# A change to a kernel

A Trainium2 kernel in Tile. Each change is traced through the code before it is run; then its result is given, and at the end why.

## The inputs

From the reference program:

~~~python
D_MODEL = 1024
BATCH = 1
SEQ = 1024
DEPTH = 1
PLE_DIM = 256
SB_HEADS = 8
SB_HEAD_DIM = 64
SB_WIDTH = SB_HEADS * SB_HEAD_DIM
SB_BLOCK = 128
ML_HEADS = 4
ML_HEAD_DIM = 128
ML_WIDTH = ML_HEADS * ML_HEAD_DIM
ML_CHUNK = 128
CONV_WIDTH = 4
PEER_HEADS = 8
PEER_KEYS = 128
PEER_EXPERTS = PEER_KEYS * PEER_KEYS
PEER_QDIM = 256
PEER_HALF = PEER_QDIM // 2
PEER_TOPK = 16
PEER_BLOCK = 128
ALPHA = (2.0 * DEPTH) ** 0.25
BETA = (8.0 * DEPTH) ** -0.25
LN_EPS = 1e-5
IN_SIZES = (SB_WIDTH, SB_WIDTH, SB_WIDTH, ML_WIDTH, ML_WIDTH, ML_WIDTH, ML_WIDTH, ML_HEADS, ML_HEADS, D_MODEL, D_MODEL)
IN_WIDTH = sum(IN_SIZES)
kernel_name = 'hybrid_stickbreak_mlstm_peer_deepnorm'
_first_inputs = setup_inputs
~~~

The reference program's inputs, by name, type and shape:

~~~text
x: float32 [1, 1024, 1024]
p: float32 [1, 1, 1024, 256]
ln0_g: float32 [1024]
ln0_b: float32 [1024]
w_in: float32 [1, 1024, 5640]
b_igate: float32 [1, 4]
b_fgate: float32 [1, 4]
conv_w: float32 [1, 4, 1024]
conv_b: float32 [1, 1024]
w_branch_sb: float32 [1, 512, 1024]
w_branch_ml: float32 [1, 512, 1024]
w_out: float32 [1, 1024, 1024]
ln1_g: float32 [1, 1024]
ln1_b: float32 [1, 1024]
peer_wq: float32 [1, 1024, 2048]
peer_k1: float32 [1, 128, 128]
peer_k2: float32 [1, 128, 128]
peer_u: float32 [1, 16384, 1024]
peer_v: float32 [1, 16384, 1024]
w_ple_gate: float32 [1, 1024, 1024]
w_ple: float32 [1, 256, 1024]
ln2_g: float32 [1, 1024]
ln2_b: float32 [1, 1024]
~~~

## The kernel

This version passes the check below. Parts that the changes do not touch are left out, as marked.

~~~python
import math
from contextlib import ExitStack
from itertools import chain
import concourse.bass as bass
import concourse.tile as tile
from concourse import mybir
from concourse._compat import with_exitstack
from concourse.masks import make_identity
F32 = mybir.dt.float32
F32R = mybir.dt.float32r
U32 = mybir.dt.uint32
U16 = mybir.dt.uint16
AF = mybir.ActivationFunctionType
OP = mybir.AluOpType
AX = mybir.AxisListType
D = 1024
S = 1024
P = 128
NTB = S // P
NH = 8
NM = 4
NE = 16384
ALPHA = 2.0 ** 0.25
LN_EPS = 1e-5
NEG = -(2.0 ** 100)
LOW = -3.0e38
ROW_US = 1.15
CD = 20
ED = 1
K = 6
ORDER = [(0, 1), (2, 3, 4)]
NC4 = 4
NR4 = 2
NC2 = 7
NCS = 7
RANKS = [(0, 0, 1, 16), (16, 1, 2, 8), (24, 2, 3, 5), (29, 3, 4, 4), (33, 4, 5, 3), (36, 5, 8, 2), (42, 8, 16, 1)]
NC50 = 50
STEP = 32768.0
def _classes():
    r, to = [], 0
    for lo in range(0, 16, 4):
        blocks = []
        for a0 in range(lo + 4):
            b0, b1 = lo // (a0 + 1), (lo + 4) // (a0 + 1)
            if b0 == b1:
                continue
            of, first, _, nb = [x for x in RANKS if x[1] <= a0 < x[2]][0]
            if blocks and blocks[-1][3] == a0 and blocks[-1][4:6] == (b0, b1) and blocks[-1][6] == (nb, first):
                blocks[-1] = blocks[-1][:3] + (a0 + 1,) + blocks[-1][4:]
            else:
                blocks.append((to, of + (a0 - first) * nb + b0, a0, a0 + 1, b0, b1, (nb, first)))
            to += b1 - b0
        r.append((blocks, to))
    return r
CLASSES = _classes()
BLOCKS = [(0, 1), (2, 3, 4), (5, 6, 7)]
DENSE = (3, 4, 7)
OFF = (0, 256, 0)
HOTS = "DAAD"
RATES = {"mix": 1.0, "branch": 1.0, "keys": 1.0, "choose": 1.0, "last": 1.0, "dense": 1.0}
FAST = {0}
FASTQ = {0}
SLOTS = 5
W = 384
TABLES = {AF.Exp: "natural_log_exp_and_others", AF.Ln: "natural_log_exp_and_others",
          AF.Sigmoid: "sigmoid_and_others", AF.Gelu: "gelu_and_others"}
class Merge:
    def __init__(self, *gens):
        self.live = [[0.0, i, g] for i, g in enumerate(gens)]
    def __iter__(self):
        now = 0.0
        while self.live:
            e = min(self.live, key=lambda x: x[:2])
            try:
                e[0] += next(e[2])
            except StopIteration:
                self.live.remove(e)
                continue
            t = min(x[0] for x in self.live)
            yield max(0.0, t - now)
            now = max(now, t)
class Stream:
    def __init__(self, load, split, ahead):
        self.items, self.load, self.split, self.ahead = [], load, split, ahead
        self.n, self.raw, self.out = 0, [], []
    def get(self, ap):
        assert self.items[self.n][0] is ap
        while len(self.out) < len(self.items) and len(self.out) <= self.n + 1:
            while len(self.raw) < len(self.items) and len(self.raw) <= self.n + self.ahead:
                self.raw.append(self.load(self.items[len(self.raw)][0]))
            i = len(self.out)
            self.out.append(self.split(self.raw[i]) if self.items[i][1] else [self.raw[i]])
        self.n += 1
        return self.out[self.n - 1]
@with_exitstack
def body(ctx: ExitStack, tc: tile.TileContext, a, out):
    nc = tc.nc
    sb = ctx.enter_context(tc.tile_pool(name="sb", bufs=1))
    ps = ctx.enter_context(tc.tile_pool(name="ps", bufs=1, space=bass.MemoryType.PSUM))
    dr = ctx.enter_context(tc.tile_pool(name="dr", bufs=1, space=bass.MemoryType.DRAM))
    vec, pe, pool, dma = nc.vector, nc.tensor, nc.gpsimd, nc.sync
    def order(after, before, kind=mybir.DependencyClass.NoSync):
        tc.add_manual_dep(after.ins, before.ins.name,
                          mybir.DependencyInfo(kind, mybir.DependencyReason.DATA), reason="order")
    class Chain:
        def __init__(self, depth):
            self.depth, self.past, self.gate = depth, [], None
        def __getattr__(self, op):
            def f(*args, **kw):
                x = getattr(vec, op)(*args, **kw)
                if self.gate:
                    order(x, self.gate, mybir.DependencyClass.Sync)
                self.past.append(x)
                if len(self.past) > self.depth:
                    order(x, self.past.pop(0), mybir.DependencyClass.Sync)
                return x
            return f
    class Act:
        table = load = None
        used = []
        def activation(self, o, i, f, **kw):
            want = TABLES.get(f)
            if want and want != self.table:
                self.load, self.table = nc.scalar.preload_act_table_set(want), want
                for x in self.used:
                    order(self.load, x)
                self.used = []
            x = nc.scalar.activation(o, i, f, **kw)
            if want:
                order(x, self.load)
                self.used.append(x)
        def loose(self, o, i, f):
            x = nc.scalar.activation(o, i, f)
            if self.table not in (None, TABLES[f]):
                order(nc.scalar.preload_act_table_set(self.table), x)
        def copy(self, o, i):
            nc.scalar.activation(o, i, AF.Copy)
    act = Act()
    def T(shape, dt, tag, bufs=1):
        return sb.tile(shape, dt, name=tag, tag=tag, bufs=bufs)
    def PT(tag, shape=(P, 512)):
        return ps.tile(list(shape), F32, name=tag, tag=tag, bufs={"g": 4, "z": 2, "m": 2}[tag])
    def c6(name, shape=(P, 4, W), dt=F32):
        return sb.tile(list(shape), dt, name=name, tag="c6", bufs=8)
    def c4(name, shape=(P, D)):
        return sb.tile(list(shape), F32, name=name, tag="c4", bufs=NC4)
    def r4(name):
        return sb.tile([P, D], F32, name=name, tag="r4", bufs=NR4)
    def c2(name, shape=(P, 512), dt=F32):
        return sb.tile(list(shape), dt, name=name, tag="c2", bufs=NC2)
    def csel(name, shape=(P, 512)):
        return sb.tile(list(shape), F32, name=name, tag="cs", bufs=NCS)
    first = [c4("xt") for _ in BLOCKS[0]]
    for j, xt in enumerate(first):
        dma.dma_start(xt, a["x"][j * P:(j + 1) * P, :])
    ident = T([P, P], F32, "ident")
    make_identity(nc, ident)
    identr = T([P, P], F32R, "identr")
    vec.tensor_copy(identr, ident)
    nident = T([P, P], F32, "nident")
    vec.tensor_scalar(nident, ident, -1.0, None, op0=OP.mult)
    qz = T([P, 2, 2, P], F32, "qz")
    vec.memset(qz, 0.0)
    alf = T([P, P], F32, "alf")
    vec.tensor_scalar(alf, ident, ALPHA, None, op0=OP.mult)
    zero = c2("zero")
    vec.memset(zero, 0.0)
    zrow = T([36, P], F32, "zrow")
    vec.memset(zrow, 0.0)
    ones4 = zrow[0:NM]
    vec.memset(ones4, 1.0)
    tmp = c2("tmp")
    pool.affine_select(tmp[:, :P], zero[:, :P], pattern=[[-1, P]], compare_op=OP.is_gt, fill=NEG, base=0,
                       channel_multiplier=1)
    maskz = T([P, P], F32R, "maskz")
    vec.tensor_copy(maskz, tmp[:, :P])
    tmp = c2("tmp")
    pool.affine_select(tmp[:, :P], zero[:, :P], pattern=[[1, P]], compare_op=OP.is_ge, fill=NEG, base=0,
                       channel_multiplier=-1)
# ... lines 180 to 182 left out
    for blocks, _ in CLASSES:
        for to, src, a0, a1, b0, b1, (nb, _) in blocks:
            pool.iota(posn[:, to:to + (a1 - a0) * (b1 - b0)], pattern=[[nb, a1 - a0], [1, b1 - b0]], base=src,
                      channel_multiplier=0, allow_small_or_imprecise_dtypes=True)
    vec.tensor_scalar(posn, posn, STEP, None, op0=OP.mult)
    iota128 = T([P, P], F32, "iota128")
    pool.iota(iota128, pattern=[[1, P]], base=0, channel_multiplier=0, allow_small_or_imprecise_dtypes=True)
    convw = T([P, 8, 4], F32, "convw")
    dma.dma_start(convw, a["convw"])
# ... lines 192 to 202 left out
    dma.dma_start(k12, a["k12"])
    def split(src, hi, lo):
        act.activation(hi, src, AF.Copy)
        vec.tensor_tensor(lo, src, hi, op=OP.subtract)
    def load_piece(ap):
        wf = T([P] + list(ap.shape[1:]), F32, "wf", 8)
        dma.dma_start(wf, ap)
        return wf
    def split_piece(wf):
        if wf.shape[1] == 2:
            hl = [T([P, 2, 512], F32R, "wf", 8) for _ in range(2)]
            split(wf, *hl)
            return hl
        halves = []
        for i in range(2):
            halves.append([c2("hl", (P, 4, P), F32R) for _ in range(2)])
            split(wf[:, 4 * i:4 * i + 4, :], *halves[i])
        return halves
    stream = Stream(load_piece, split_piece, 4)
    def mm(o, l, r, first, last):
        if len(l) == 1:
            pe.matmul(o, l[0], r[0], start=first, stop=last)
        else:
            pe.matmul(o, l[0], r[0], start=first, stop=False)
            pe.matmul(o, l[0], r[1], start=False, stop=False)
            pe.matmul(o, l[1], r[0], start=False, stop=last)
    class Plain:
        def __init__(self, *ts):
            self.ts = ts
        def put(self, q, c, src, gb):
            for k in range(4):
                act.activation(self.ts[q][:, k, c], src[:, k, :], AF.Identity, scale=gb[:, 0, 4 * q + k, None],
                               bias=gb[:, 1, 4 * q + k, None])
        def __call__(self, pc):
            return [self.ts[pc // 2][:, pc % 2 * 2:pc % 2 * 2 + 2, :]]
    class Halves:
        def __init__(self):
            self.hl = [[T([P, 4, 2 * P], F32R, "vr", K) for _ in range(2)] for _ in range(2)]
        def put(self, q, c, src, gb):
            split(src, self.hl[0][q][:, :, c], self.hl[1][q][:, :, c])
        def __call__(self, pc):
            i = pc % 2 * 2
            return [t[pc // 2][:, i:i + 2, :] for t in self.hl]
    def gemm(unit, other, blocks, evac, wide, width):
        npc = len(unit)
        acc = [PT("g") for _ in blocks]
        for pc in range(npc):
            w = stream.get(unit[pc])
            o = other(pc)
            for n, b in enumerate(blocks):
                c = slice(b * P, (b + 1) * P)
                for kk in range(2):
                    first, last = pc == 0 and kk == 0, pc == npc - 1 and kk == 1
                    if wide:
                        mm(acc[n], [t[:, kk, c] for t in o], [t[:, kk, :] for t in w], first, last)
                    else:
                        mm(acc[n][:, :width], [t[:, kk, c] for t in w], [t[:, kk, :] for t in o], first, last)
            us = len(blocks) * 8 * (width * 0.4167 + 3) * 1e-3
            if pc < npc - 1:
# ... lines 262 to 265 left out
    def load_ln(i):
        r = []
        for n in "gb":
            src = a[f"ln{i}_{n}"]
            t = T([P, D], F32, f"ln2{n}") if i == 2 else c4(f"ln{n}_")
            dma.dma_start(t, bass.AP(tensor=src.tensor, offset=src.offset, ap=[[0, P], [1, D]]))
            r.append(t)
        return r
    def standard(xt, st, read=None):
        s0, s1, q0, q1, m, v, y, c = (st[:, k:k + 1] for k in range(8))
        halves = [xt[:, k * 512:(k + 1) * 512] for k in range(2)]
        junk = c2("junk")
        if read:
            for h, s in zip(halves, (s0, s1)):
# ... lines 280 to 309 left out
        for _ in range(3):
# ... lines 311 to 319 left out
    def transpose_to(xt, xT, b, gb):
        for q in range(2):
            pt = PT("m")
            for k in range(4):
                pe.transpose(pt[:, k * P:(k + 1) * P], xt[:, (4 * q + k) * P:(4 * q + k + 1) * P], ident)
            xT.put(q, slice(b * P, (b + 1) * P), pt.rearrange("p (k t) -> p k t", k=4), gb)
    h1Ts = T([P, 8, SLOTS * P], F32, "h1T")
# ... lines 327 to 335 left out
    h0d = dr.tile([S, D], F32, name="h0d")
    h1d = dr.tile([S, D], F32, name="h1d")
    kTd = dr.tile([4, P, S], F32, name="kTd")
    vSd = dr.tile([4, P, NTB, P], F32, name="vSd")
    based = dr.tile([S, D], F32, name="based")
    ND = len(DENSE)
    Gd = dr.tile([ND, 8, 2, P, 64, 16], F32, name="Gd")
    def units(name):
        ap = a[name]
        return [[ap[u, pc] for pc in range(ap.shape[1])] for u in range(ap.shape[0])]
    plan = []
    def planned(name, order=None, fast=False):
        us = units(name)
        r = []
        for u in (range(len(us)) if order is None else order):
            stream.items += [(p, fast) for p in us[u]]
            r.append(us[u])
        return r
# ... lines 354 to 377 left out
    def pre(o):
        gb = load_ln(0) if o.i in FAST else None
        o.hT = Halves() if o.i in FAST else Plain(*[c6("hT")[:, :, :o.w] for _ in range(2)])
        xs = first if o.i == 0 else []
        for j in range(o.n):
            r = slice(o.t0 + j * P, o.t0 + (j + 1) * P)
            if o.i == 0:
                if j == 0:
                    for _ in layer_norm(xs, *gb):
                        pass
            else:
                xs.append(c4("xt"))
                dma.dma_start(xs[j], a["x"][r, :])
                standard(xs[j], T([P, 8], F32, "ns", 2), True)
                yield 4.0
            if o.i in FAST:
                dma.dma_start(h0d[r, :], xs[j])
            transpose_to(xs[j], o.hT, j, lnT[:, 0])
            yield 3.0
    def project(o):
        w, t0, hT = o.w, o.t0, o.hT
        rh = hT
        wiff = c2("wiff", (P, 8, 64))
        vec.memset(wiff[:, :, :36], 0.0)
        for c in range(2):
            dma.dma_start(wiff[:, :, 32 * c:32 * c + 4], a["wif"][:, :, 4 * c:4 * c + 4])
        wif = [wiff]
        if o.i in FAST:
            wif = [c2("wifs", (P, 8, 64), F32R) for _ in range(2)]
            split(wiff[:, :, :36], *[t[:, :, :36] for t in wif])
        pg = PT("m")
        for k in range(8):
            mm(pg[:36, :w], [t[:, k, :36] for t in wif], [t[:, k % 2, :] for t in hT(k // 2)], k == 0, k == 7)
        o.g = T([36, W], F32, "ifg", 1)[:, :w]
        F = slice(32, 32 + NM)
        fl = c2("fl")[:, :w]
        vec.tensor_scalar(o.g[0:NM], pg[0:NM, :w], bif[0:NM], None, op0=OP.add)
        vec.tensor_scalar(o.g[F], pg[F, :w], bif[F], None, op0=OP.add)
        act.activation(fl[F], o.g[F], AF.Abs)
        act.activation(fl[F], fl[F], AF.Exp, scale=-1.0)
        act.activation(fl[F], fl[F], AF.Ln, bias=1.0)
        vec.scalar_tensor_tensor(o.g[F], o.g[F], 0.0, fl[F], op0=OP.min, op1=OP.subtract)
        yield 24 * w * 0.42e-3
        o.qT = c6("qT")
        o.vx = T([P, 3, NM, 129], F32, "vx", 1)
        vec.memset(o.vx[:, :, :, 128:129], 1.0)
        def stored(dst, n):
            def f(m, p_):
                t = c2("stored")[:, :n]
                act.activation(t, p_[:, :n], AF.Copy)
                d = dst(m)
                dma.dma_start(d, t if len(d.shape) == 2 else t.rearrange("p (a b) -> p a b", a=4))
            return f
        tb, wm = o.tbs, o.q["main"]
        yield from gemm(wm[0], rh, range(4), stored(lambda m: kTd[m, :, t0:t0 + w], w), False, w)
        yield from gemm(wm[1], rh, range(o.n), stored(
            lambda n: vSd[:, :, tb[n], :].rearrange("a p d -> p a d"), 512), True, 512)
        yield from gemm(wm[2], rh, range(4), lambda m, p_: act.activation(o.qT[:, m, :w], p_[:, :w], AF.Copy),
                        False, w)
    def recurrent(o):
        w, rh, wm = o.w, o.hT, o.q["main"]
        def ev_conv(m, p_):
            raw = c2("raw")
            vec.tensor_copy(raw[:, 0:3], halo[:, m, :])
            act.activation(raw[:, 3:3 + w], p_[:, :w], AF.Copy)
            vec.tensor_copy(halo[:, m, :], raw[:, w:w + 3])
            y = o.cqk[m // 4][:, m % 4, :]
            act.activation(y, raw[:, 3:3 + w], AF.Identity, bias=convb[:, m:m + 1], scale=convw[:, m, 0:1])
            for j in range(1, 4):
                vec.scalar_tensor_tensor(y, raw[:, 3 - j:3 - j + w], convw[:, m, j:j + 1], y,
                                         op0=OP.mult, op1=OP.add)
        o.cqk = [c6("cqk")[:, :, :w] for _ in range(2)]
        yield from gemm(wm[3], rh, range(4), ev_conv, False, w)
        yield from gemm(wm[4], rh, range(4), lambda m, p_: ev_conv(m + 4, p_), False, w)
        o.mo = [csel("mo") for _ in range(o.n)]
        yield from gemm(wm[5], rh, range(o.n), lambda n, p_: act.activation(o.mo[n], p_, AF.Copy), True, 512)
        for m in range(8):
            sg = c2("csg")[:, :w]
            y = o.cqk[m // 4][:, m % 4, :]
            act.activation(sg, y, AF.Sigmoid)
            vec.scalar_tensor_tensor(y, y, 1.0 if m < 4 else 128.0 ** -0.5, sg, op0=OP.mult, op1=OP.mult)
        for n in range(o.n):
            act.activation(o.mo[n], o.mo[n], AF.Sigmoid)
        yield from gemm(wm[6], rh, range(o.n), lambda n, p_: act.activation(
            o.vx[:, n, :, 0:128], p_.rearrange("p (h d) -> p h d", h=NM), AF.Copy), True, 512)
    def attention(o):
        o.os = c6("osT")
        kl = o.t0 + o.w
        work = []
        for pr in range(4):
            for j in range(o.n):
                for e in range(2):
                    nb = o.tbs[j] + 1
                    cs = [(4, nb - 4), (0, 4)] if nb > 4 else [(0, nb)]
                    row = {"pr": pr, "j": j, "e": e, "nb": nb, "carry": 0.0, "done": [], "n": len(cs)}
                    work += [(row, lo, n, i == 0) for i, (lo, n) in enumerate(cs)]
        kv = {}
        def load(pr):
            kt = c4("kt")
            dma.dma_start(kt[:, :kl], kTd[pr, :, :kl])
            vt = c4("vt", (P, NTB, P))
            dma.dma_start(vt[:, :kl // P, :], vSd[pr, :, :kl // P, :])
            kv[pr] = kt, vt
        load(0)
        live = {}
        def s1(k):
            row, lo, n, first = work[k]
            pr, j, e, w = row["pr"], row["j"], row["e"], n * P
            if pr + 1 not in kv and pr < 3:
                load(pr + 1)
            rows = slice(e * 64, e * 64 + 64)
            q = row["q"] = qz[:, (pr * o.n + j) % 2, e, :]
            if first:
                act.activation(q[rows], o.qT[rows, pr, j * P:(j + 1) * P], AF.Copy, scale=0.125)
            pz = PT("z")
            pe.matmul(pz[:, :w], q, kv[pr][0][:, lo * P:lo * P + w], start=True, stop=True)
            if first:
                pe.matmul(pz[:, w - P:w], identr, maskz, start=False, stop=True, skip_group_check=True)
            sp = c2("asp")[:, :w]
            act.activation(sp, pz[:, :w], AF.Abs)
            act.activation(sp, sp, AF.Exp, scale=-1.0)
            act.activation(sp, sp, AF.Ln, bias=1.0)
            rt = c2("art")[:, :w]
            act.activation(rt, pz[:, :w], AF.Relu)
            live[k] = sp, rt
        def s2(k):
            row = work[k][0]
            sp, rt = live[k]
            vec.tensor_tensor_scan(sp[:, ::-1], sp[:, ::-1], rt[:, ::-1], row["carry"], OP.add, OP.add)
            row["carry"] = sp[:, 0:1]
        def s3(k):
            row, lo, n, first = work[k]
            sp = live.pop(k)[0]
            kt = kv[row["pr"]][0]
            pw = PT("m")
            for s in range(n):
                c = slice(s * P, (s + 1) * P)
                last = first and s == n - 1
                pe.matmul(pw[:, c], kt[:, (lo + s) * P:(lo + s + 1) * P], row["q"], start=True, stop=False)
                pe.matmul(pw[:, c], sp[:, c], nident, start=False, stop=not last)
                if last:
                    pe.matmul(pw[:, c], maskz, identr, start=False, stop=True)
            wT = c2("awT")
            act.activation(wT[:, :n * P], pw[:, :n * P], AF.Exp)
            row["done"].append((lo, n, wT))
        def s4(k):
            row = work[k][0]
            if len(row["done"]) < row["n"]:
                return
            rows = slice(row["e"] * 64, row["e"] * 64 + 64)
            po = PT("m")
            i = 0
            vt = kv[row["pr"]][1]
            for lo, n, wT in row["done"]:
                for s in range(n):
                    pe.matmul(po[:, :P], vt[:, lo + s, :], wT[:, s * P:(s + 1) * P],
                              start=i == 0, stop=i == row["nb"] - 1)
                    i += 1
            act.copy(o.os[rows, row["pr"], row["j"] * P:(row["j"] + 1) * P], po[rows, :P])
        N = len(work)
        for k in range(N + 3):
            if k < N:
                s1(k)
            if 0 <= k - 1 < N:
                s2(k - 1)
            if 0 <= k - 2 < N:
                s3(k - 2)
            if 0 <= k - 3 < N:
                s4(k - 3)
            yield 3.0 * (work[min(k, N - 1)][2] * P + 100) / 612
    def mlstm(o):
        li, lf, (mq, mk), vx = o.g[0:NM], o.g[32:32 + NM], o.cqk, o.vx
        for j in range(o.n):
            tsl = slice(j * P, (j + 1) * P)
            mo = o.mo[j]
            R = csel("mR", (P, 4, P))
            bcum, M, nM = (R[0:NM, i, :] for i in (1, 2, 3))
            R = R[0:68, 0, :]
            vec.memset(R, 0.0)
            G = R[0:NM, :]
            vec.tensor_tensor_scan(bcum, lf[:, tsl], zrow[32:32 + NM], 0.0, OP.add, OP.add)
            vec.tensor_tensor(G, li[:, tsl], bcum, op=OP.subtract)
            vec.tensor_tensor_scan(M, G, G, mprev, OP.max, OP.max)
            vec.tensor_scalar(nM, M, -1.0, None, op0=OP.mult)
            vec.tensor_scalar(R[32:32 + NM, :], nM, mprev, None, op0=OP.add)
            vec.tensor_tensor(R[64:64 + NM, :], nM, bcum, op=OP.subtract)
            dg = T([NM, NM], F32, "mdg", 1)
            vec.tensor_tensor(mprev, nM[:, P - 1:P], mprev, op=OP.add)
            vec.tensor_scalar(dg, ident[:NM, :NM], mprev, None, op0=OP.mult)
            vec.tensor_tensor(mprev, bcum[:, P - 1:P], M[:, P - 1:P], op=OP.add)
            pS = PT("m")
            for h in range(NM):
                pe.matmul(pS[:, h * P:(h + 1) * P], mk[:, h, tsl], mq[:, h, tsl], start=True, stop=True)
            sw = c2("msw", (P, NM, P))
            act.activation(sw, pS.rearrange("p (h t) -> p h t", h=NM), AF.Copy)
            yield 3.0
            pc = PT("m")
            pe.transpose(pc[:, :68], R, ident[:68, :68])
            pe.matmul(pc[:, 128:128 + NM], ones4, dg, start=True, stop=True)
            col = T([P, 68], F32, "mcolT", 1)
            vec.tensor_copy(col, pc[:, :68])
            ae = T([P, 3, NM], F32, "mae", 2)
            act.activation(ae[:, 2, :], pc[:, 128:128 + NM], AF.Exp)
            act.activation(ae[:, 0, :], col[:, 32:36], AF.Exp)
            vec.tensor_scalar(ae[:, 1, :], col[:, 64:68], 88.7, None, op0=OP.min)
            act.activation(ae[:, 1, :], ae[:, 1, :], AF.Exp)
            yield 2.0
            pE = PT("m")
            for h in range(NM):
                pe.matmul(pE[:, h * P:(h + 1) * P], identr, maskm, start=True, stop=False)
                pe.matmul(pE[:, h * P:(h + 1) * P], ident[:NM, h:h + 1].to_broadcast([NM, P]), nM,
                          start=False, stop=True)
            E = c2("mE", (P, NM, P))
            for h in range(NM):
                act.activation(E[:, h, :], pE[:, h * P:(h + 1) * P], AF.Exp, bias=col[:, h:h + 1])
            vec.tensor_tensor(sw, E, sw, op=OP.mult)
            yield 3.0
            pK = PT("m")
            for h in range(NM):
                pe.transpose(pK[:, h * P:(h + 1) * P], mk[:, h, tsl], ident)
            kn = c2("mkn", (P, NM, P))
            vec.tensor_tensor(kn, pK.rearrange("p (h e) -> p h e", h=NM),
                              E[:, :, P - 1:P].to_broadcast([P, NM, P]), op=OP.mult)
            yield 2.0
            nd = T([P, NM, 129], F32, "mnd", 1)
            for hp in range(2):
                p1 = PT("m", (P, 2, 129))
                for e in range(2):
                    h = 2 * hp + e
                    pe.matmul(p1[:, e, :], mq[:, h, tsl], Cst[h], start=True, stop=True)
                for e in range(2):
                    h = 2 * hp + e
                    act.activation(nd[:, h, :], p1[:, e, :], AF.Copy, scale=ae[:, 0, h:h + 1])
                yield 1.0
                p2 = PT("m", (P, 2, 129))
                for e in range(2):
                    h = 2 * hp + e
                    pe.matmul(p2[:, e, :], sw[:, h, :], vx[:, j, h, :], start=True, stop=True)
                vec.tensor_tensor(nd[:, 2 * hp:2 * hp + 2, :], nd[:, 2 * hp:2 * hp + 2, :], p2, op=OP.add)
                yield 1.0
                pC = PT("m", (P, 2, 129))
                for e in range(2):
                    h = 2 * hp + e
                    pe.matmul(pC[:, e, :], kn[:, h, :], vx[:, j, h, :], start=True, stop=True)
                for e in range(2):
                    h = 2 * hp + e
                    vec.scalar_tensor_tensor(Cst[h], Cst[h], ae[:, 2, h:h + 1], pC[:, e, :],
                                             op0=OP.mult, op1=OP.add)
                yield 1.0
            dn = T([P, NM], F32, "mdn", 2)
            act.activation(dn, nd[:, :, 128], AF.Abs)
            vec.tensor_tensor(dn, dn, ae[:, 1, :], op=OP.max)
            vec.reciprocal(dn, dn)
            om = csel("mom", (P, NM, P))
            for h in range(NM):
                vec.scalar_tensor_tensor(om[:, h, :], nd[:, h, 0:128], dn[:, h:h + 1],
                                         mo[:, h * P:(h + 1) * P], op0=OP.mult, op1=OP.mult)
            yield 3.0
            po = PT("m")
            for h in range(NM):
                pe.transpose(po[:, h * P:(h + 1) * P], om[:, h, :], ident)
            act.activation(mq[:, :, tsl], po.rearrange("p (k t) -> p k t", k=4), AF.Copy)
            yield 2.0
    def back(acc, hT, n, u, by, alone=False):
        for k in range(4):
            pe.matmul(acc[:, k * P:(k + 1) * P], hT(2 * u + k // 2)[0][:, k % 2, n * P:(n + 1) * P], by,
                      start=alone, stop=alone, skip_group_check=not alone)
    def gates(o):
        o.yT = [c6("yT")[:, :, :o.w] for _ in range(2)]
        for u in range(2):
            yield from gemm(o.q["gate"][u], o.hT, range(4), lambda m, p_: act.copy(o.yT[u][:, m, :], p_[:, :o.w]),
                            False, o.w)
    def branch(o):
        w = o.w
        yT = o.yT
        for u in range(2):
            act.activation(yT[u], yT[u], AF.Sigmoid)
        for br, src in enumerate((o.os, o.cqk[0])):
            for u in range(2):
                gt = [None] * 4
                def gate(m, p_):
                    gt[m] = c2("gt_")[:, :w]
                    act.activation(gt[m], p_[:, :w], AF.Sigmoid)
                def mix(m, p_):
                    yt = yT[u][:, m, :]
                    if br == 0:
                        vec.tensor_tensor(yt, p_[:, :w], yt, op=OP.mult)
                    else:
                        vec.tensor_tensor(gt[m], p_[:, :w], gt[m], op=OP.mult)
                        vec.tensor_tensor(yt, yt, gt[m], op=OP.add)
                if br == 1:
                    yield from gemm(o.q["gate"][2 + u], o.hT, range(4), gate, False, w)
                yield from gemm(o.q["mix"][2 * br + u], Plain(src[:, :, :w]), range(4), mix, False, w)
        mx = [c4("mx") for _ in range(o.n)]
        if o.i in FAST:
# ... lines 673 to 678 left out
        for n in range(o.n):
            st = T([P, 8], F32, "ns", 2)
            for u in range(2):
                acc = PT("g")
                for k in range(8):
                    pe.matmul(acc, yT[k // 4][:, k % 4, n * P:(n + 1) * P], wo[u][k // 2][:, k % 2, :],
                              start=k == 0, stop=k == 7)
                    if k == 0 and o.i not in FAST:
                        back(acc, o.hT, n, u, alf)
                c = slice(u * 512, (u + 1) * 512)
# ... lines 689 to 700 left out
    def best(v, s, VI, head, half):
        V, I = (t[:, half, head, :] for t in VI)
        v.max(V[:, 0:8], s)
        v.max_index(I[:, 0:8], V[:, 0:8], s)
        v.match_replace(s, V[:, 0:8], s, LOW)
        v.max(V[:, 8:16], s)
        v.max_index(I[:, 8:16], V[:, 8:16], s)
    def keys(o):
        w = o.w
        r1 = o.h1
        o.hold = [c6("hold", (P, 8, P)) for _ in range(2)] if o.i == 0 and o.n == 2 else None
        o.VI = [(T([P, 2, NH, 16], F32, "V", 3), T([P, 2, NH, 16], U16, "I", 3)) for _ in range(o.n)]
        def ev_q(u):
            def f(m, p_):
                hh = u * 4 + m
                head, half = hh // 2, hh % 2
                q = c2("pq")[:, :w]
                act.activation(q, p_[:, :w], AF.Copy)
                psc = PT("m")
                for j in range(o.n):
                    pe.matmul(psc[:, j * P:(j + 1) * P], q[:, j * P:(j + 1) * P], k12[:, half, :],
                              start=True, stop=True)
                sc = c2("sc", (P, 4, P))
                n = 1 if o.hold else o.n
                act.activation(sc[:, :n], psc[:, :n * P].rearrange("p (j n) -> p j n", j=n), AF.Copy)
                for j in range(n):
                    best(vec, sc[:, j, :], o.VI[j], head, half)
                if o.hold:
                    act.copy(o.hold[hh // 8][:, hh % 8, :], psc[:, P:2 * P])
            return f
        for u in range(4):
            yield from gemm(o.q["q"][u], r1, range(4), ev_q(u), False, w)
    def embed(o):
        r1 = o.h1
        pTf = c4("pTf", (P, 2, 512))[:, :, :o.w]
        dma.dma_start(pTf, a["pT"][:, :, o.t0:o.t0 + o.w])
        for u in range(2):
            c = slice(u * 512, (u + 1) * 512)
            gs = [c2("gs") for _ in range(o.n)]
            yield from gemm(o.q["ple"][u][0], r1, range(o.n),
                            lambda n, p_: act.activation(gs[n], p_, AF.Sigmoid), True, 512)
            def ev_p(n, p_):
                r = slice(o.t0 + n * P, o.t0 + (n + 1) * P)
                vec.tensor_tensor(gs[n], gs[n], p_, op=OP.mult)
                if o.i in FASTQ:
                    h = c2("h1p")
                    dma.dma_start(h, h1d[r, c])
                    vec.scalar_tensor_tensor(gs[n], h, ALPHA, gs[n], op0=OP.mult, op1=OP.add)
                else:
                    h = PT("m")
                    back(h, r1, n, u, ident, True)
                    vec.scalar_tensor_tensor(gs[n], h, ALPHA, gs[n], op0=OP.mult, op1=OP.add)
                    if o.tbs[n] not in DENSE:
                        h1 = c2("h1p")
                        act.copy(h1, h)
                        dma.dma_start(h1d[r, c], h1)
                dma.dma_start(based[r, c], gs[n])
                if u == 1:
                    ex.add(o.tbs[n])
            yield from gemm(o.q["ple"][u][1], lambda pc: [pTf], range(o.n), ev_p, True, 512)
    chosen = {}
    cvec, evec = Chain(CD), Chain(ED)
    def choose(o, tbs):
        for tb in tbs:
            j = tb - o.tbs[0]
            V, I = o.VI[j]
            if o.hold and j == 1:
                for hh in range(2 * NH):
                    best(cvec, o.hold[hh // 8][:, hh % 8, :], o.VI[j], hh // 2, hh % 2)
# ... lines 770 to 813 left out
            for i, (_, n) in enumerate(CLASSES):
                k = slice(4 * i, 4 * i + 4)
                step = NH if n * 4 * NH <= D else NH // 2
                for h in range(0, NH, step):
# ... lines 818 to 820 left out
                    cvec.tensor_tensor(eq, ci[:, h, None, :n].to_broadcast(shape),
                                       fp[:, h, k, None].to_broadcast(shape), op=OP.subtract)
                    cvec.tensor_reduce(idf[:, h, k], eq, axis=AX.X, op=OP.min, apply_absolute_value=True)
                    yield 2 * (step * 4 * n + 60) * 1.05e-3
            vidx = T([P, P], U32, "vidx", 5)
# ... lines 826 to 835 left out
            else:
                chosen[tb] = vidx, gt
                cvec.gate = x if o.hold and j == 0 else None
                ex.add(tb)
                yield 1.0
    def spread(tb, vidx, gt):
# ... lines 842 to 848 left out
        by = HOTS
        pt = PT("z", (P, 4, P))
        pe.transpose(pt[:, 0], f[:, 0], ident)
        pe.transpose(pt[:, 1], f[:, 1], ident)
        pe.transpose(pt[:, 2], gt.rearrange("p h k -> p (h k)"), ident)
        act.copy(sel[:, 0:3], pt[:, 0:3])
        if "A" in by:
            act.activation(sel[:, 3], pt[:, 2], AF.Copy, scale=-1.0)
        yield 2.0
        for q in range(8):
            st = [c4("stage", (P, 64, 16)) for _ in range(2)]
            for t in range(q * 16, q * 16 + 16, 4):
                A, B = (csel(n, (P, 4, P)) for n in ("ohA", "ohB"))
# ... lines 862 to 871 left out
                for k in range(4):
                    pe.matmul(pg[:, k], B[:, k], A[:, k], start=True, stop=True)
                for i in range(2):
                    act.copy(st[i][:, :, t % 16:t % 16 + 4],
                             pg[:, :, i * 64:(i + 1) * 64].rearrange("p k i -> p i k"))
                yield 2.0
            for i in range(2):
                dma.dma_start(Gd[d, q, i], st[i])
    def slot(tb):
        o = [o for o in blks if tb in o.tbs][0]
        j = tb - o.tbs[0]
        return o.h1T[:, :, j * P:(j + 1) * P]
    def halve():
        r = [[c6("h1s", dt=F32R) for _ in range(2)] for _ in range(2)]
        for q in range(2):
            for d, tb in enumerate(DENSE):
                c = slice(d * P, (d + 1) * P)
                split(slot(tb)[:, 4 * q:4 * q + 4, :], *[t[:, :, c] for t in r[q]])
        return r
    def dense(h1s):
# ... lines 892 to 895 left out
        def back(e, y, wv):
            for d in range(ND):
                for c in range(2):
                    pe.matmul(acc[d][c], y[:, d * P:(d + 1) * P], wv[:, c * 512:(c + 1) * 512],
                              start=e == 0, stop=e == P - 1)
        def load(e):
            if e < P:
                i, k = divmod(e, 64)
                src = Gd[:, :, i, :, k:k + 8, :].rearrange("d q p i t -> p (d q) i t")
                for c in range(2):
                    dma.dma_start(gp[e // 8 % 2][c], src[:, 4 * ND * c:4 * ND * (c + 1)])
        load(0)
        for e in range(P):
# ... lines 909 to 922 left out
            if len(todo) > 1:
                back(*todo.pop(0))
            yield 9.2
        back(*todo.pop(0))
        g, b = ln2
        hs = []
# ... lines 929 to 938 left out
    class Experts:
        def __init__(self):
            self.todo, self.ready, self.gens = [], [], []
            self.e = self.v = None
            self.fifo = []
            self.rate = 1.0
            self.half = []
        def add(self, tb):
            self.half.append(tb)
            if self.half.count(tb) == 2:
                self.todo.append(tb)
        def row(self, idx, s, use):
            vr = T([P, D], F32, "vr", K)
            pool.indirect_dma_start(out=vr, out_offset=None, in_=use[0],
                                    in_offset=bass.IndirectOffsetOnAxis(ap=idx[:, s:s + 1], axis=0))
            self.fifo.append((vr, use[1]))
            while len(self.fifo) >= K:
                self.pop()
        def pop(self):
            vr, f = self.fifo.pop(0)
            f(vr)
        def flush(self):
            while self.fifo:
                self.pop()
        def first(self, tb):
            vidx, gt = chosen[tb]
            w = T([P, P], F32, "w", 2)
            h = r4("h1r")
            dma.dma_start(h, h1d[tb * P:(tb + 1) * P, :])
            for s in range(P):
                self.row(vidx, s, (a["u"], lambda vr, s=s: evec.scalar_tensor_tensor(
                    vr, vr, 1.0, h, op0=OP.mult, op1=OP.mult, accum_out=w[:, s:s + 1])))
                yield ROW_US
            self.flush()
            self.ready.append((tb, w, vidx, gt))
        def second(self, tb, w, vidx, gt):
            act.loose(w, w, AF.Gelu)
            vec.tensor_tensor(w, w, gt.rearrange("p h k -> p (h k)"), op=OP.mult)
            acc = r4("acc")
            dma.dma_start(acc, based[tb * P:(tb + 1) * P, :])
            for s in range(P):
                self.row(vidx, s, (a["v"], lambda vr, s=s: evec.scalar_tensor_tensor(
                    acc, vr, w[:, s:s + 1], acc, op0=OP.mult, op1=OP.add)))
                yield ROW_US
            self.flush()
            g, b = ln2
            for _ in layer_norm([acc], g, b):
                dma.dma_start(out[tb * P:(tb + 1) * P, :], acc)
            yield 1.0
        def step(self):
            if self.e is None and self.todo and len(self.ready) < 1:
                self.e = self.first(self.todo.pop(0))
            if self.v is None and self.ready:
                self.v = self.second(*self.ready.pop(0))
            t = None
            for k in "ev":
                g = getattr(self, k)
                if g is not None:
                    try:
                        t = (t or 0.0) + next(g)
                    except StopIteration:
                        setattr(self, k, None)
                        t = t or 0.0
            return t
    ex = Experts()
    ln2 = []
    def main():
        yield from pre(blks[0])
        ln2.extend(load_ln(2))
        for i, o in enumerate(blks):
            if i == 0:
                yield from project(o)
            ex.rate = RATES["mix"]
            yield from Merge(attention(o), chain(recurrent(o), Merge(mlstm(o), gates(o))))
            ex.rate = RATES["branch"]
            yield from branch(o)
            ex.rate = RATES["keys"]
            if i + 1 < len(blks):
                nxt = blks[i + 1]
                yield from Merge(keys(o), pre(nxt))
                ex.rate = RATES["choose"]
                yield from Merge(choose(o, ORDER[i]), chain(embed(o), project(nxt)))
            else:
                h1s = halve()
                yield from keys(o)
                ex.rate = RATES["last"]
                yield from Merge(choose(o, [t for t in o.tbs if t in DENSE]), embed(o))
                ex.rate = RATES["dense"]
                yield from Merge(choose(o, [t for t in o.tbs if t not in DENSE]), dense(h1s))
    now = bg = 0.0
    for c in main():
        now += c * ex.rate
        while bg < now:
            t = ex.step()
            if t is None:
                bg = now
                break
            bg += t
    while ex.step() is not None:
        pass
def _pieces(w):
    k, n = w.shape
    return w.reshape(k // 256, 2, P, n // 512, 512).transpose(3, 0, 2, 1, 4)
def layout(i):
    w_in = i["w_in"][0]
    r = {
        "x": i["x"][0],
        "pT": i["p"][0, 0].T.reshape(2, P, S).transpose(1, 0, 2),
        "wmain": _pieces(w_in[:, :3584]),
        "wif": w_in[:, 3584:3592].reshape(8, P, 8).transpose(1, 0, 2),
        "wgate": _pieces(w_in[:, 3592:]),
        "b_i": i["b_igate"][0][:, None],
        "b_f": i["b_fgate"][0][:, None],
        "convw": i["conv_w"][0].T.reshape(8, P, 4).transpose(1, 0, 2),
        "convb": i["conv_b"][0].reshape(8, P).T,
        "wbsb": _pieces(i["w_branch_sb"][0]),
        "wbml": _pieces(i["w_branch_ml"][0]),
        "wout": _pieces(i["w_out"][0]),
        "wq": _pieces(i["peer_wq"][0]),
        "k12": _np_stack([i["peer_k1"][0].T, i["peer_k2"][0].T]),
        "uE": i["peer_u"][0].reshape(P, P, 8, P).transpose(0, 3, 2, 1),
        "u": i["peer_u"][0],
        "v": i["peer_v"][0],
        "wpg": _pieces(i["w_ple_gate"][0]),
        "wple": _pieces(i["w_ple"][0]),
    }
    r["lnT"] = _np_stack([_np_stack([_row(i[f"ln{n}_{c}"]).reshape(8, P).T for c in "gb"]) for n in range(2)])
    for n in range(3):
        for c in "gb":
            r[f"ln{n}_{c}"] = _row(i[f"ln{n}_{c}"])
    return r
def _row(v):
    return v if v.ndim == 1 else v[0]
def _np_stack(parts):
    import numpy as np
    return np.stack(parts, axis=1)
def kernel(**inputs):
    import numpy as np
    import concourse.bacc as bacc
    from concourse.bass_utils import run_bass_kernel_spmd
    nc = bacc.Bacc("TRN2", target_bir_lowering=False, num_devices=1, dynamic_dma_scratch_size=4096)
    arrays, aps = {}, {}
    for name, v in layout({k: np.asarray(v) for k, v in inputs.items()}).items():
        v = np.ascontiguousarray(v)
        arrays[f"in_{name}_dram"] = v
        aps[name] = nc.dram_tensor(f"in_{name}_dram", v.shape, mybir.dt.from_np(v.dtype), kind="ExternalInput").ap()
    out = nc.dram_tensor("out_0_dram", (S, D), F32, kind="ExternalOutput").ap()
    with tile.TileContext(nc, schedule_with_timeline_sim=True) as tc:
        body(tc, aps, out)
    r = run_bass_kernel_spmd(nc, [arrays], core_ids=[0])
    return r.results[0]["out_0_dram"].reshape(1, S, D)
~~~

## The check

Each version is built for the chip and then run in the instruction-level simulator with its race detector on. The run must end, and the outputs must be finite and agree with the reference within bounds. A version can fail by a data race, a semaphore race, a deadlock, NaN or inf, wrong values, a read of memory that it has not written, or a refusal by the build. The simulator fills memory that was never written with NaN and refuses most reads of bytes that still belong to an earlier tile. Tile gives a tile its slot at its first write; tiles of one tag take their slots in the order in which the code first writes them, while other ready work may be reordered; a deadlock over slots is found when the kernel is built.

## Change 1, to the kernel above

~~~diff
--- before.py
+++ after.py
@@ -31,7 +31,7 @@
 ORDER = [(0, 1), (2, 3, 4)]
 NC4 = 4
 NR4 = 2
-NC2 = 7
+NC2 = 8
 NCS = 7
 RANKS = [(0, 0, 1, 16), (16, 1, 2, 8), (24, 2, 3, 5), (29, 3, 4, 4), (33, 4, 5, 3), (36, 5, 8, 2), (42, 8, 16, 1)]
 NC50 = 50
@@ -493,30 +493,28 @@
             pe.matmul(pz[:, :w], q, kv[pr][0][:, lo * P:lo * P + w], start=True, stop=True)
             if first:
                 pe.matmul(pz[:, w - P:w], identr, maskz, start=False, stop=True, skip_group_check=True)
+            zs = c2("azs")[:, :w]
+            act.copy(zs, pz[:, :w])
             sp = c2("asp")[:, :w]
             act.activation(sp, pz[:, :w], AF.Abs)
             act.activation(sp, sp, AF.Exp, scale=-1.0)
             act.activation(sp, sp, AF.Ln, bias=1.0)
             rt = c2("art")[:, :w]
             act.activation(rt, pz[:, :w], AF.Relu)
-            live[k] = sp, rt
+            live[k] = sp, rt, zs
         def s2(k):
             row = work[k][0]
-            sp, rt = live[k]
+            sp, rt, _ = live[k]
             vec.tensor_tensor_scan(sp[:, ::-1], sp[:, ::-1], rt[:, ::-1], row["carry"], OP.add, OP.add)
             row["carry"] = sp[:, 0:1]
         def s3(k):
             row, lo, n, first = work[k]
-            sp = live.pop(k)[0]
-            kt = kv[row["pr"]][0]
+            sp, _, zs = live.pop(k)
             pw = PT("m")
             for s in range(n):
                 c = slice(s * P, (s + 1) * P)
-                last = first and s == n - 1
-                pe.matmul(pw[:, c], kt[:, (lo + s) * P:(lo + s + 1) * P], row["q"], start=True, stop=False)
-                pe.matmul(pw[:, c], sp[:, c], nident, start=False, stop=not last)
-                if last:
-                    pe.matmul(pw[:, c], maskz, identr, start=False, stop=True)
+                pe.matmul(pw[:, c], zs[:, c], ident, start=True, stop=False)
+                pe.matmul(pw[:, c], sp[:, c], nident, start=False, stop=True)
             wT = c2("awT")
             act.activation(wT[:, :n * P], pw[:, :n * P], AF.Exp)
             row["done"].append((lo, n, wT))
@@ -535,15 +533,14 @@
                     i += 1
             act.copy(o.os[rows, row["pr"], row["j"] * P:(row["j"] + 1) * P], po[rows, :P])
         N = len(work)
-        for k in range(N + 3):
+        for k in range(N + 2):
+            if 0 <= k - 2 < N:
+                s4(k - 2)
             if k < N:
                 s1(k)
             if 0 <= k - 1 < N:
                 s2(k - 1)
-            if 0 <= k - 2 < N:
-                s3(k - 2)
-            if 0 <= k - 3 < N:
-                s4(k - 3)
+                s3(k - 1)
             yield 3.0 * (work[min(k, N - 1)][2] * P + 100) / 612
     def mlstm(o):
         li, lf, (mq, mk), vx = o.g[0:NM], o.g[32:32 + NM], o.cqk, o.vx
@@ -1076,7 +1073,7 @@
     import numpy as np
     import concourse.bacc as bacc
     from concourse.bass_utils import run_bass_kernel_spmd
-    nc = bacc.Bacc("TRN2", target_bir_lowering=False, num_devices=1, dynamic_dma_scratch_size=4096)
+    nc = bacc.Bacc("TRN2", target_bir_lowering=False, num_devices=1, dynamic_dma_scratch_size=2048)
     arrays, aps = {}, {}
     for name, v in layout({k: np.asarray(v) for k, v in inputs.items()}).items():
         v = np.ascontiguousarray(v)
~~~

### Trace

1. The hunks, in order.
- `NC2` 7 to 8: one more slot of tag "c2" in SBUF, `(P, 512)` fp32, 2048 bytes per partition.
- `s1`: new c2 tile `zs`, written by `act.copy(zs, pz[:, :w])` from PSUM tag "z"; `live[k]` gains it.
- `s2`: unpacks three values.
- `s3`: recomputing `kt`·`q` and the mask matmul give way to `zs[:, c]` against `ident`; PSUM tag "m".
- Loop: order becomes s4(k-2), s1(k), s2(k-1), s3(k-1), over `N + 2` trips.
- `dynamic_dma_scratch_size` 4096 to 2048.

2. Space. The c2 tag grows by 2048 bytes per partition and the scratch argument falls by 2048. The total cannot be formed, because allocations sit in omitted lines. The Trainium skill, "SBUF — State Buffer", describes the DMA scratch as the carveout for the SWDGE descriptor rings. The gathers in `Experts.row` use that path: `pool.indirect_dma_start` into `[P, D]`, 128 rows each. Whether 2048 holds the descriptors of one such gather the Trainium skill does not say. This stays an open possibility.

3. Values of `s3`. `pz[:, :w]` is q^T·k with shape [query, key]. When `first` is set, the diagonal block has `identr`^T·`maskz` added. `matmul(pw[:, c], zs[:, c], ident)` yields zs^T, shape [key, query], including maskz^T. The old lines gave kt^T·q plus maskz^T·`identr`, which is the same matrix. Masked entries hold about -2^100; times 1 is finite, times 0 is 0. `sp` and `rt` are 0 there, so `Exp` gives 0. A fully masked query row gives weights of 0, with no inf.

4. Operands and flags. `zs` and `ident` are both F32 in SBUF, `ident` is written by `make_identity` at the top, and `zs[:, :w]` is written with `w = n * P`, the exact range that `s3` reads. The mask matmul adds onto bits set by the `start=True` matmul in the same "z" bank. In `pw`, each block runs start then stop before the next block's `start=True`, so no open group loses its bits. All five readers of `pz` are ScalarE instructions, so no second reading engine enters the bank.

5. The `s4` guard `if len(row["done"]) < row["n"]: return`. Can s4 fire twice or never? For a two-chunk row at items a and a+1: s3(a) runs in trip a+1. Trip a+2 opens with s4(a) while `done` has 1 entry, and it returns. s3(a+1) follows in that trip. Trip a+3 runs s4(a+1) with 2 entries and `start=i == 0`, `stop=i == row["nb"] - 1`. The last trip, N+1, runs s4(N-1), whose s3 ran in trip N. Each row fires once.

6. `row["carry"]`. s2(a) sets it to `sp[:, 0:1]` in trip a+1 and s2(a+1) reads it in trip a+2. `sp` of item a is still a referenced tile, so its slot is held until that read. `qz` is now read by `s1` alone, which shortens its lifetime.

7. c2 slots held by attention, block 0 (tbs 0, 1; `nb` is 1 or 2, single chunks). Trip k, after s4(k-2) frees awT(k-2): zs, sp, rt of k-1 are live (3), and s1(k) writes three more (6). s2(k-1) frees rt(k-1), giving 5. The matmuls of s3(k-1) free zs and sp of k-1, then awT(k-1) is written. Peak 6.

8. Blocks 1 and 2, two-chunk rows (`nb > 4`: tb 4 in block 1, all of 5, 6, 7). Trip a+2: s4(a) returns, so awT(a) stays. sp(a) stays for the carry. zs, sp, rt of a+1 are live. That is 5. s1(a+2) writes zs (6th), sp (7th), rt (8th). All 8 slots are then attention's. Nothing among them is freed before s2(a+1), which follows in program order. The old pipeline had no `zs` and left room under 7.

9. Does another stream hold a c2 tile across a yield? `Merge(attention(o), chain(recurrent(o), Merge(mlstm(o), gates(o))))` interleaves at yields. In `mlstm`, `sw = c2("msw", ...)` is written before `yield 3.0` and last read in the `p2` matmuls of `hp` 1, at least six yields later. `E` lives across one yield, and `kn` lives from its write to the `pC` matmuls. So `mlstm` holds 1 to 2 c2 tiles for most of each j trip.

10. Do the two coincide? Block 2: per `pr`, items have n = 2,4,2,4,3,4,3,4,4,4,4,4. Costs are 1.745, 2.37 and 3.0, totalling 2·1.745 + 2·2.37 + 8·3 ≈ 32.2, or about 129 for four `pr`. The visible gemm cost is `len(blocks) * 8 * (width * 0.4167 + 3) * 1e-3`, about 5.2 per piece with 4 pieces per unit. If those are the yields (partly left out), `recurrent` takes about 84. `mlstm` then runs with `gates` merged in, from 84 onward, while attention is in `pr` 2 and 3. Every second attention trip is an a+2 trip, about 6 units apart. `sw` is held for 3+2+3+2+1+1+1+1 = 14 units or more. An a+2 trip falls inside that span: 8 + 1 = 9 tiles in program order against `bufs=NC2` = 8.

11. Can reordering rescue it? With `sw` held, rt(a+2) has no slot. s2(a+1) needs sp(a+1), rt(a+1) and sp(a), all already written, and it depends on no unwritten c2 tile. Ready work may be reordered, so VectorE can run it and free rt(a+1); sp(a) goes once the s3(a) matmuls are also done. The matmuls of s3(a+1) need only a "m" bank, and they free zs(a+1). This corrects the implied deadlock of step 10: the count of 9 is only in program order.

12. The count when first writes keep code order. First writes keep code order: zs, sp, rt of a+2 precede awT(a+1). Stuck until then are awT(a), which waits on s4(a+1), and `sw`, `E` or `kn`, whose readers may wait on later c2 writes. That is 1 + 3 + 2 = 6, and awT(a+1) is the 7th. "m" order: `pw`(a+1) is written after the previous "m" tile, whose evacuation targets (`sw`, `E`, `kn`, awT(a)) come earlier in c2 order than zs(a+2). With 2 "m" banks, `pw`(a+1) takes one, and nothing earlier waits on a later slot. A demand of up to 7 fits in 8. In block 0 the `hl` halves are dormant, since `wf.shape[1] == 2` for these pieces, and attention's peak is lower.

13. Neighbours on ScalarE. `act.copy` calls `nc.scalar.activation` directly, so it adds no manual edge. The chains on `Exp`, `Ln` and `Sigmoid` order activations against table loads, not against each other; in program order Exp of awT(a+1) comes after the Ln of sp(a+2), which matches the c2 write order. The removed matmuls carried no manual waits. c4 use of `kt` ends earlier than before.

14. Weighing. Values, flags, the guard and the carry all close on printed lines. The riskiest new access is the write of `rt` in s1(a+2) when c2 is full; it is closed by the scan in `s2`, which needs no new slot and frees `rt`. Possible faults remain: a slot deadlock under a schedule that does not hoist that scan, then a halved descriptor scratch too small for the gathers. Neither is certain from the printed lines. The forecast is a pass.

Verdict before the run: it passes the check (chance of passing: 66 in 100).

### Result

The version passed the check.

## Why change 1 passed

A near version deadlocked:

~~~text
DeadlockException: Deadlock detected!
Tile z_13050 (needed by I-13051, InstMatmult from kernel.py::493) is waiting for a slot of tag 'z' (without tag= or offset=, a tile's tag is its name) of pool 'ps' (bufs=2); all of that tag's slots are held by z_12944, z_12999.
Tile art_12952 (needed by I-12953, InstActivation from kernel.py::128) is waiting for a slot of tag 'c2' of pool 'sb' (bufs=7); all of that tag's slots are held by asp_12886, asp_12948, awT_12902, azs_12884, azs_12946, mkn_12918, msw_12701.
[cut]
~~~

From that version to this one:

~~~diff
--- before.py
+++ after.py
@@ -32,5 +32,5 @@
 NC4 = 4
 NR4 = 2
-NC2 = 7
+NC2 = 8
 NCS = 7
 RANKS = [(0, 0, 1, 16), (16, 1, 2, 8), (24, 2, 3, 5), (29, 3, 4, 4), (33, 4, 5, 3), (36, 5, 8, 2), (42, 8, 16, 1)]
@@ -534,13 +534,12 @@
             act.copy(o.os[rows, row["pr"], row["j"] * P:(row["j"] + 1) * P], po[rows, :P])
         N = len(work)
-        for k in range(N + 3):
+        for k in range(N + 2):
+            if 0 <= k - 2 < N:
+                s4(k - 2)
             if k < N:
                 s1(k)
             if 0 <= k - 1 < N:
                 s2(k - 1)
-            if 0 <= k - 2 < N:
-                s3(k - 2)
-            if 0 <= k - 3 < N:
-                s4(k - 3)
+                s3(k - 1)
             yield 3.0 * (work[min(k, N - 1)][2] * P + 100) / 612
     def mlstm(o):
@@ -1075,5 +1074,5 @@
     import concourse.bacc as bacc
     from concourse.bass_utils import run_bass_kernel_spmd
-    nc = bacc.Bacc("TRN2", target_bir_lowering=False, num_devices=1, dynamic_dma_scratch_size=4096)
+    nc = bacc.Bacc("TRN2", target_bir_lowering=False, num_devices=1, dynamic_dma_scratch_size=2048)
     arrays, aps = {}, {}
     for name, v in layout({k: np.asarray(v) for k, v in inputs.items()}).items():
~~~

The tightest place is the "c2" pool, where `zs = c2("azs")` adds a third tile per work item, held until `s3`.

The message shows the near version failing there. `art_12952` waits for a slot (bufs=7) held by two `asp`, two `azs`, one `awT`, `mkn` and `msw`, and `z_13050` finds both "z" slots taken. That loop called `s3(k - 2)` after `s1(k)`, so `zs` and `sp` of items k-2 and k-1 were both still held. The `rt` named is likely that of the later item; which reader closes the cycle is cut from the message. The build found it, so no program was produced. The original kernel, with the same loop and 7 slots, had no `zs` and kept only `sp` for `s3`.

The deciding rule comes from the check's statement: first writes of one tag keep code order, other ready work may move. Two lines satisfy it. `s3(k - 1)` directly after `s2(k - 1)` lets the scan and the `pw` matmuls free `rt`, `zs` and `sp` without a new c2 slot. What can stay held until the next `awT` is written is one `awT`, three tiles of the next item and two `mlstm` tiles: 6, plus the new one, 7. `NC2 = 8` covers that. Either edit alone: not run.

The trace in hindsight. Step 12 decided it: 1 + 3 + 2 held, the new `awT` seventh, against `NC2 = 8`. The near message confirms two `mlstm` tiles (`mkn`, `msw`) beside attention's.

Step 4 is false in "All five readers of `pz`": there are three, the copy to `zs`, `Abs` and `Relu`; `Exp` and `Ln` read `sp`. All three are ScalarE, so its conclusion holds.

Step 8 is false in "left room under 7": in the old loop `s4(a + 1)` still read both `awT` tiles of a two-chunk row at the end of trip a+4, so `s1(a + 4)` brought attention to 7 tiles in program order (two `awT`, `sp` of a+2, `sp` and `rt` of a+3 and a+4), which is all of `NC2 = 7`.

Step 10 rested on left-out `gemm` yields, and step 2's space total could not be formed. The result settles that the build finds space, accepts scratch 2048 and meets no slot deadlock; whether 2048 holds the gathers' descriptors on a chip is not run.

To carry over. When a pipelined stage gains a tile in a shared tag, count the tiles that cannot be freed before the tag's next first write, including those held across yields by merged streams, and compare that count with `bufs`.
